# A change to a kernel

A Trainium2 kernel in Tile. Each change is traced through the code before it is run; then its result is given, and at the end why.

## The inputs

From the reference program:

~~~python
D_MODEL = 1024
BATCH = 1
SEQ = 512
DEPTH = 1
CHUNK = 64
EPS = 1e-6
POOL_WINDOWS = (2, 4, 8, 16)
POOL_WIDTH = D_MODEL
POOL_GROUP = POOL_WIDTH // len(POOL_WINDOWS)
LRU_WIDTH = D_MODEL
LRU_BLOCKS = 16
LRU_BLOCK = LRU_WIDTH // LRU_BLOCKS
CONV_WIDTH = 4
LRU_C = 8.0
SB_HEADS = 8
SB_HEAD_DIM = 128
SB_WIDTH = SB_HEADS * SB_HEAD_DIM
Q_BLOCK = 128
N_BRANCH = 3
IN_COLS = POOL_WIDTH + LRU_WIDTH + 3 * SB_WIDTH + N_BRANCH * D_MODEL
D_FF = ((8 * D_MODEL + 3 * 256 - 1) // (3 * 256)) * 256
kernel_name = "hybrid_pool_rglru_stickbreak_block"
_drawn_inputs = setup_inputs
def setup_inputs(seed: int = 0) -> dict:
    key = jax.random.key(seed)
    ks = jax.random.split(key, 24)
    f32 = jnp.float32
    nrm = lambda k, shape, s: jax.random.normal(k, shape, f32) * s
    u = jax.random.uniform(ks[13], (DEPTH, LRU_WIDTH), f32, minval=0.9, maxval=0.999)
    p = u ** (1.0 / LRU_C)
    lru_lambda = jnp.log(p) - jnp.log1p(-p)
    return {
        "x": nrm(ks[0], (BATCH, SEQ, D_MODEL), 1.0),
        "norm_mix": 1.0 + nrm(ks[1], (DEPTH, D_MODEL), 0.02),
        "w_in": nrm(ks[2], (DEPTH, D_MODEL, IN_COLS), D_MODEL ** -0.5),
        "b_gate": nrm(ks[3], (DEPTH, N_BRANCH * D_MODEL), 0.01),
        "w_pool": nrm(ks[4], (DEPTH, len(POOL_WINDOWS), POOL_GROUP, POOL_GROUP), POOL_GROUP ** -0.5),
        "pool_scale": 1.0 + nrm(ks[5], (DEPTH, POOL_WIDTH), 0.1),
        "conv_w": nrm(ks[6], (DEPTH, CONV_WIDTH, LRU_WIDTH), CONV_WIDTH ** -0.5),
        "conv_b": nrm(ks[7], (DEPTH, LRU_WIDTH), 0.01),
        "w_rg": nrm(ks[8], (DEPTH, LRU_BLOCKS, LRU_BLOCK, LRU_BLOCK), LRU_BLOCK ** -0.5),
        "b_rg": nrm(ks[9], (DEPTH, LRU_WIDTH), 0.01),
        "w_ig": nrm(ks[10], (DEPTH, LRU_BLOCKS, LRU_BLOCK, LRU_BLOCK), LRU_BLOCK ** -0.5),
        "b_ig": nrm(ks[11], (DEPTH, LRU_WIDTH), 0.01),
        "lru_lambda": lru_lambda,
        "q_norm": 1.0 + nrm(ks[14], (DEPTH, SB_HEAD_DIM), 0.02),
        "k_norm": 1.0 + nrm(ks[15], (DEPTH, SB_HEAD_DIM), 0.02),
        "w_branch": nrm(ks[16], (DEPTH, N_BRANCH, D_MODEL, D_MODEL), D_MODEL ** -0.5),
        "w_out": nrm(ks[17], (DEPTH, D_MODEL, D_MODEL), D_MODEL ** -0.5),
        "norm_ffn": 1.0 + nrm(ks[18], (DEPTH, D_MODEL), 0.02),
        "w_ffn_gate": nrm(ks[19], (DEPTH, D_MODEL, D_FF), D_MODEL ** -0.5),
        "w_ffn_up": nrm(ks[20], (DEPTH, D_MODEL, D_FF), D_MODEL ** -0.5),
        "w_ffn_down": nrm(ks[21], (DEPTH, D_FF, D_MODEL), D_FF ** -0.5),
    }
def setup_inputs(seed=0):
    import zlib
    import numpy as np
    out = dict(_drawn_inputs(seed))
    spreads = {}
    factors = {'norm_mix': 3.849,
     'b_gate': 8.0,
     'b_rg': 56.405,
     'b_ig': 48.043,
     'q_norm': 8.0,
     'k_norm': 8.0,
     'norm_ffn': 4.571,
     'conv_b': 6.204}
    for name, (base, spread) in spreads.items():
        noise = np.random.default_rng([zlib.crc32(name.encode()), seed]).standard_normal(out[name].shape)
        drawn = base * np.exp(spread * noise) if base else spread * noise
        out[name] = __import__('jax').numpy.asarray(drawn.astype(out[name].dtype))
    for name, factor in factors.items():
        out[name] = (out[name] * factor).astype(out[name].dtype)
    return out
~~~

## The kernel

This version passes the check below. Parts that the changes do not touch are left out, as marked.

~~~python
from contextlib import ExitStack
import concourse.bass as bass
import concourse.tile as tile
from concourse import mybir
from concourse.masks import make_identity
from concourse._compat import with_exitstack
F32 = mybir.dt.float32
F32R = mybir.dt.float32r
BF16 = mybir.dt.bfloat16
AF = mybir.ActivationFunctionType
ALU = mybir.AluOpType
AX = mybir.AxisListType
PSUM = bass.MemoryType.PSUM
P = 128
# ... lines 15 to 29 left out
H = S // 2
AHEAD = 200
PAD = 41
# ... lines 33 to 39 left out
VEC_SIZES = [
    ("norm_mix", 8), ("b_gate", 24), ("pool_scale", 8), ("conv_w", 32), ("conv_b", 8),
    ("b_rg", 8), ("b_ig", 8), ("lru_lambda", 8), ("q_norm", 1), ("k_norm", 1), ("norm_ffn", 8),
]
VOFF = {}
_o = 0
for _n, _s in VEC_SIZES:
    VOFF[_n] = _o
    _o += _s
NV = _o
# ... lines 50 to 55 left out
def layer_kernel(ctx: ExitStack, tc: tile.TileContext, x, xt, vecs, w_in, w_qkv7, w_gate7, w_pool, w_rg, w_ig,
# ... lines 57 to 60 left out
    cst = ctx.enter_context(tc.tile_pool(name="cst", bufs=1))
# ... lines 62 to 78 left out
    def in_order(ap, b=H):
        w = ap.ndim == 3
        if b == H:
            return ap.rearrange("p w (b a) -> p w a b" if w else "p (b a) -> p a b", b=b)
        return ap.rearrange("p (c b a) -> p c a b", a=2, b=b)
    def two(ap, b=H):
        w = ap.ndim == 3
        if b == H:
            return ap.rearrange("p w (a b) -> p w a b" if w else "p (a b) -> p a b", b=b)
        return ap.rearrange("p (c a b) -> p c a b", a=2, b=b)
# ... lines 89 to 103 left out
    def split_w(raw, shape, n, o=0):
# ... lines 105 to 109 left out
        with tc.high_priority(60):
            act(hi, raw, AF.Copy)
            dve.tensor_tensor(lo, raw, hi.bitcast(F32), ALU.subtract)
# ... lines 113 to 122 left out
    def add_gate(br, c):
        add_chunk256(("gate", br, c), w_in, 5120 + br * 1024 + c * 256)
    def add_branch(br, c):
        add_chunk256(("br", br, c), w_branch[br], c * 256)
    def add_pool(g):
        add_chunk256(("pool", g), w_in, g * 256)
    def add_lru(c):
        add_chunk256(("lru", c), w_in, 1024 + c * 256)
# ... lines 131 to 195 left out
    for br in BRANCHES[:2]:
        for c in range(4):
            add_branch(br, c)
# ... lines 199 to 244 left out
    def mm3(ps, lh, ll, rh, rl, start, stop, skip=False, b=H):
        rh, rl = il(rh, b), il(rl, b)
        nc.tensor.matmul(ps, lh, rh, start=start, stop=False, skip_group_check=skip)
        nc.tensor.matmul(ps, lh, rl, start=False, stop=False, skip_group_check=skip)
        nc.tensor.matmul(ps, ll, rh, start=False, stop=stop, skip_group_check=skip)
    def product(a_, b_, ps, half, first, last, ws=(0, 1)):
        for w in ws:
            o = ps[:, w, half * H:(half + 1) * H]
            for k in range(4):
                for n, (a, b) in enumerate(((0, 0), (0, 1), (1, 0))):
                    nc.tensor.matmul(o, a_[a][:, w, k, :], il2(b_[b][:, k, :]),
                                     start=first and n == k == 0,
                                     stop=last and n == 2 and k == 3, skip_group_check=True)
    vt = cst.tile([P, NV], F32, tag="vt", name="vt")
    def vcol(name, i=0):
        o = VOFF[name] + i
        return vt[:, o:o + 1]
    cst.tile([P, PAD], F32, tag="pad", name="pad")
    warm = cst.tile([P, S], BF16, tag="warm", name="warm")
    dve.memset(warm, 1.0)
    idn = cst.tile([P, P], F32, tag="idn", name="idn")
    make_identity(nc, idn)
    ones = cst.tile([P, P], F32, tag="ones", name="ones")
    nc.gpsimd.memset(ones, 1.0)
    mhalf = cst.tile([P, 32], F32, tag="mhalf", name="mhalf")
    nc.gpsimd.memset(mhalf, -0.5)
    def rsqrt(y, ms, n, sfx, t=None, eng=dve):
        if t is None:
            t = cst.tile([P] + list(n), F32, tag="rsq" + sfx[0], name="rsq" + sfx, bufs=2)
        e = mhalf[:, 0:n[0]] if len(n) == 1 else mhalf[:, 0:8].rearrange("p (a b) -> p a b", a=2)
        nc.gpsimd.tensor_tensor(t, ms, e, ALU.pow)
        eng.tensor_tensor(y, t, t, ALU.mult)
        eng.tensor_tensor(y, y, ms, ALU.mult)
        eng.tensor_scalar(y, y, -0.5, 1.5, ALU.mult, ALU.add)
        eng.tensor_tensor(y, y, t, ALU.mult)
    merged = []
    pairs = []
    bg = []
    abg = []
    def nothing():
        pass
    def tick(n=1):
        for _ in range(n):
            if abg:
                abg.pop(0)()
            for _ in range(1 + (len(bg) > 8 and "many" in state)):
                if bg:
                    bg.pop(0)()
    def half_chunk(pss, key, half, rhs, nticks, lo_last=False):
        wh, wl = weights(*key, half)
        if lo_last:
            for lo in range(2):
                for j in range(2):
                    for k in range(4 * half, 4 * half + 4):
                        for w, r in (((wl, 0),) if lo else ((wh, 0), (wh, 1))):
                            nc.tensor.matmul(pss[j], w[:, k % 4, j * P:(j + 1) * P], il(rhs[k][r]),
                                             start=k == 0 and not lo and r == 0,
                                             stop=k == KT - 1 and bool(lo))
            return
        for j in range(2):
            for kk in range(4):
                k = 4 * half + kk
                cs = slice(j * P, (j + 1) * P)
                mm3(pss[j], wh[:, kk, cs], wl[:, kk, cs], rhs[k][0], rhs[k][1],
                    k == 0, k == KT - 1)
            tick(nticks)
    def chunk_psum(key, pool, pair=False):
        nm = "ps_" + "_".join(map(str, key))
        if pool is None:
            return [pmm.tile([P, S], F32, tag="mm", name=nm + f"_{j}") for j in range(2)]
        t = pool.tile([P, 2, S], F32, tag="mm", name=nm)
        return t if pair else [t[:, j, :] for j in range(2)]
    def chan_chunk(key, rhs, nticks=0, pool=None, pair=False):
        pss = chunk_psum(key, pool, pair)
        for half in range(2):
            half_chunk(pss if type(pss) is list else [pss[:, j, :] for j in range(2)], key, half, rhs,
                       nticks)
        return pss
    def merge(br, c, pss, gts):
        for j in range(2):
            if br == BRANCHES[0]:
                if j == 0:
# ... lines 327 to 337 stand in the diff
    gd = {(br, c): dr.tile([2 * P, S], F32, tag=f"gd{br}{c}", name=f"gd{br}{c}")
          for br in range(2) for c in range(4)}
    gd2 = {(cc, j): dr.tile([P, 2, S], F32, tag=f"gd2{cc}{j}", name=f"gd2{cc}{j}")
           for cc in range(2) for j in range(2)}
    yd = [[dr.tile([P, 4, S], F32R, tag=f"yd{p_}{i}", name=f"yd{p_}{i}") for i in range(2)]
          for p_ in "hl"]
    HH = [hp.tile([P, 4, S], F32R, tag=f"HH{i}", name=f"HH{i}") for i in range(2)]
    HL = [hp.tile([P, 4, S], F32R, tag=f"HL{i}", name=f"HL{i}") for i in range(2)]
    hn = [(HH[k // 4][:, k % 4, :], HL[k // 4][:, k % 4, :]) for k in range(KT)]
    qrs = cst.tile([P, 2, 4, 8], F32, tag="qrs", name="qrs")
    qss = cst.tile([P, 4, 8], F32, tag="qss", name="qss")
    invpos = cst.tile([P, 16], F32, tag="invpos", name="invpos")
# ... lines 350 to 355 stand in the diff
        pb = first.enter_context(tc.tile_pool(name="pb", bufs=4, space=PSUM))
        def w4(shape, name, dt=F32):
            return b4(shape, name, "w", dt)
        def t4(shape, name, dt=F32):
            return b4(shape, name, "t", dt)
        wps = pb.tile([P, 2, S], F32, tag="mm", name="warm_ps")
        for i in range(WARM):
            nc.tensor.matmul(wps[:, 0, :], warm[:, 0:P], warm, start=True, stop=True)
        xp = [w4([2, S], f"xt{n}") for n in range(4)]
        xts = [xp[k // 2][:, k % 2, :] for k in range(KT)]
        hu = []
        def load_xt(k):
            nc.sync.dma_start(xts[k], xt[k * P:(k + 1) * P, :])
        def make_h(k):
            t = t4([2, S], f"hu{k}", F32R)
            hh, hl = t[:, 0, :], t[:, 1, :]
            gcol = vcol("norm_mix", k)
            act(hh, xts[k], AF.Copy, scale=gcol)
            dve.scalar_tensor_tensor(hl, xts[k], gcol, hh.bitcast(F32), ALU.mult, ALU.subtract)
            hu.append((hh, hl))
        hi0, lo0 = (t.rearrange("p (a b) -> p a b", a=2) for t in weight_tiles("whi0", "wlo0"))
        raw0 = wp.tile([P, 2, 512], F32, tag="raw", name="raw0")
        ready["first", 0] = hi0, lo0
        src0 = cols(w_in, 0, 2, 5120, 512)
        nc.sync.dma_start(vt, vecs)
        for k in range(2):
            load_xt(k)
            (nc.sync if k else nc.scalar).dma_start(raw0[:, k, :], src0[:, k, :])
            dve.tensor_copy(hi0[:, k, :], raw0[:, k, :])
            dve.tensor_tensor(lo0[:, k, :], raw0[:, k, :], hi0[:, k, :].bitcast(F32), ALU.subtract)
            make_h(k)
        load_xt(2)
        emit_next()
        make_h(2)
        load_xt(3)
        make_h(3)
        load_xt(4)
        emit_next()
        make_h(4)
        for k in range(5, KT):
            load_xt(k)
            make_h(k)
        for i in range(16):
            nc.gpsimd.memset(invpos[:, i:i + 1], 1.0 / (i + 1))
        rx = cst.tile([P, NS], F32, tag="rx", name="rx")
        rbt = b4([2, S], "rb")
        rb = rbt[:, 0, :]
        def input_rms():
            ssq = cst.tile([P, NS, 2], F32, tag="ssqa", name="ssqa")
            ms = cst.tile([P, NS], F32, tag="msa", name="msa")
            for sj in range(NS):
                t = w4([2, 512], f"xs{sj}")
                nc.sync.dma_start(t, x[sj * P:(sj + 1) * P, :].rearrange("p (e c) -> p e c", e=2))
                for ej in range(2):
                    act(t[:, ej, :], t[:, ej, :], AF.Square, accum_out=ssq[:, sj, ej:ej + 1])
            dve.tensor_tensor(ms, ssq[:, :, 0], ssq[:, :, 1], ALU.add)
            dve.tensor_scalar(ms, ms, 1.0 / D, EPS, ALU.mult, ALU.add)
            rsqrt(rx, ms, (NS,), "a")
        def rms_broadcast():
            ps = pb.tile([P, 2, S], F32, tag="mm", name="rbps")[:, 0, :]
            dg = b4([2, S], "dg")
            for s in range(NS):
                d = dg[:, 0, s * P:(s + 1) * P]
                dve.tensor_scalar(d, idn, rx[:, s:s + 1], None, ALU.mult)
                nc.tensor.matmul(ps[:, s * P:(s + 1) * P], ones, d, start=True, stop=True)
            dve.tensor_copy(rb, ps)
        hf = []
        BT = {}
        BQ = {(i, j): (HH[i][:, :, j * H:(j + 1) * H], HL[i][:, :, j * H:(j + 1) * H])
              for i in range(2) for j in range(2)}
        BQ["11"], BQ["21"], BQ["22"] = BQ[0, 0], BQ[1, 0], BQ[1, 1]
        def norm_h(n):
            t = xp[n]
            for kk in range(2):
                k = 2 * n + kk
                dve.scalar_tensor_tensor(t[:, kk, :], xts[k], vcol("norm_mix", k), rb,
                                         ALU.mult, ALU.mult)
            hf.append(t)
            i, ks = n // 2, slice(2 * (n % 2), 2 * (n % 2) + 2)
            act(HH[i][:, ks, :], t, AF.Copy)
            dve.tensor_tensor(HL[i][:, ks, :], t, HH[i][:, ks, :].bitcast(F32), ALU.subtract)
        def hblk(i, j):
            return [hf[2 * i + n][:, :, j * H:(j + 1) * H] for n in range(2)]
        def diff_h(nm, a, sign, b):
            BT[nm] = mp.tile([P, 4, H], F32, tag="m", name=f"h{nm}")
            for o, p_, q_ in zip(halves(BT[nm]), a(), b()):
                if sign > 0:
                    dve.tensor_tensor(o, p_, q_, ALU.subtract)
                else:
                    dve.scalar_tensor_tensor(o, p_, -1.0, q_, ALU.mult, ALU.subtract)
        def split_t(nm):
            h, l = t4([4, H], f"h{nm}h", F32R), t4([4, H], f"h{nm}l", F32R)
            act(h, BT[nm], AF.Copy)
            dve.tensor_tensor(l, BT[nm], h.bitcast(F32), ALU.subtract)
            BQ[nm] = h, l
        def prepare_t():
            return [lambda: diff_h("T1", lambda: hblk(0, 0), 1, lambda: hblk(0, 1)),
                    lambda: diff_h("T2", lambda: halves(BT["T1"]), -1, lambda: hblk(1, 1)),
                    lambda: diff_h("T3", lambda: hblk(1, 1), 1, lambda: hblk(0, 1)),
# ... lines 455 to 460 stand in the diff
            nlam, eb, ex, s2, acc = lt
            dve.tensor_scalar(nlam, lam, -1.0, None, ALU.mult)
            dve.tensor_tensor(ex, nlam, lam, ALU.min)
            nc.gpsimd.memset(eb, 2.718281828459045)
            nc.gpsimd.tensor_tensor(ex, eb, ex, ALU.pow)
            dve.tensor_scalar(s2, ex, 2.0, None, ALU.add)
            dve.reciprocal(s2, s2)
            dve.tensor_tensor(ex, ex, s2, ALU.mult)
            dve.tensor_tensor(s2, ex, ex, ALU.mult)
            dve.tensor_scalar(acc, s2, 1.0 / 17, 1.0 / 15, ALU.mult, ALU.add)
            for n in (13, 11, 9, 7, 5, 3, 1):
                dve.tensor_tensor(acc, acc, s2, ALU.mult)
                dve.tensor_scalar(acc, acc, 1.0 / n, None, ALU.add)
# ... lines 474 to 481 stand in the diff
                o = two(gt[:, j, :])
                g = in_order(pss[j])
# ... lines 484 to 490 stand in the diff
        bigx = cst.tile([P, 8], F32, tag="bigx", name="bigx")
        def load_lru_weights():
            raw = wp.tile([P, 8, P], F32, tag="raw", name="rawl")
            for n, src in enumerate((w_rg, w_ig)):
                bd = src.rearrange("(t two) i j -> two i t j", two=2)
                for n2 in range(2):
                    q, o = LH[n2], LH[(n + n2) % 2]
                    nc.sync.dma_start(raw[q, :, o], bd[n2])
            hi, lo = w4([8, P], "lwh", F32R), w4([8, P], "lwl", F32R)
            act(hi, raw, AF.Copy)
            dve.tensor_tensor(lo, raw, hi.bitcast(F32), ALU.subtract)
            lw["h"], lw["l"] = hi, lo
# ... lines 503 to 508 stand in the diff
            with tc.high_priority(EARLY):
                for j in range(2):
                    dve.tensor_scalar(two(xc[:, j, :]), in_order(pair[:, j, :]), vcol("conv_w", 24 + 2 * c + j),
                                      vcol("conv_b", 2 * c + j), ALU.mult, ALU.add)
            st = lru[c] = {"xc": xc}
            def conv():
                for d in range(1, 4):
                    for j in range(2):
                        x_, u_ = two(xc[:, j, :]), in_order(u[:, j, :])
                        for o, i in ((x_[:, :, d:], u_[:, :, 0:H - d]), (x_[:, 1, 0:d], u_[:, 0, H - d:])):
                            dve.scalar_tensor_tensor(o, i, vcol("conv_w", 8 * (3 - d) + 2 * c + j), o,
                                                     ALU.mult, ALU.add)
            def split():
                st["h"], st["l"] = b4([2, S], f"xch{c}", "b", F32R), b4([2, S], f"xcl{c}", "b", F32R)
                dve.tensor_copy(st["h"], xc)
                dve.tensor_tensor(st["l"], xc, st["h"].bitcast(F32), ALU.subtract)
                st["r"], st["i"] = b4([2, S], f"lr{c}"), b4([2, S], f"li{c}")
            def gates(j):
                ct = 2 * c + j
                ps = pb.tile([P, 2, S], F32, tag="mm", name=f"lg{c}{j}")
                for n, (w, x_) in enumerate((("h", "h"), ("h", "l"), ("l", "h"))):
                    for n2 in range(2):
                        q = LH[n2]
                        nc.tensor.matmul(ps[:, n2, :], lw[w][q, ct, :], il(st[x_][q, j, :]),
# ... lines 533 to 546 stand in the diff
            def both():
                gates(0)
                gates(1)
            return lambda: early(conv), lambda: early(split), both, tanh
        def lru_exp(cs):
            for c in cs:
# ... lines 553 to 564 stand in the diff
            if c < 2:
                dve.tensor_scalar(t, t, -1.0, 1.0, ALU.mult, ALU.add)
            else:
                act(t, t, AF.Identity, scale=-1.0, bias=1.0)
        def lru_input(c):
            e, s_ = lru[c]["r"], lru[c]["s"]
            dve.scalar_tensor_tensor(s_, e, 1.0, s_, ALU.add, ALU.mult)
            dve.tensor_tensor(s_, s_, lru[c]["i"], ALU.mult)
        def lru_scan(c):
            t, s_ = lru[c]["t"], lru[c]["s"]
            h = lru[c]["i"]
            for j in range(2):
                dve.tensor_tensor_scan(h[:, j, :], t[:, j, :], s_[:, j, :], 0.0, ALU.mult, ALU.add)
            lru[c] = h
        def lru_store(c):
            y = lru.pop(c)
            h, l = b4([2, S], f"yh{c}", "b", F32R), y.bitcast(F32R)
            act(h, y, AF.Copy)
            dve.tensor_tensor(l, y, h.bitcast(F32), ALU.subtract)
            for d, t in zip(yd, (h, l)):
                nc.gpsimd.dma_start(d[c // 2][:, 2 * (c % 2):2 * (c % 2) + 2, :], t)
        lru = {}
        pss = [chunk_psum(("gate", 0, c), pb) for c in range(2)]
        for k in range(KT):
            if k % 2 == 0:
                wh, wl = weights("first", k // 2)
            for w, x_ in ((wh, 0), (wl, 0), (wh, 1)):
                for n in range(4):
                    nc.tensor.matmul(pss[n // 2][n % 2], w[:, k % 2, n * P:(n + 1) * P], il(hu[k][x_]),
                                     start=k == 0 and w is wh and x_ == 0,
                                     stop=k == KT - 1 and x_ == 1)
            if k == 3:
                input_rms()
        bg.append(rms_broadcast)
        bg.extend([lambda n=n: norm_h(n) for n in range(4)])
        bg[2:2] = [lambda: gate_store(0, 0, pss[0], False)]
        bg[4:4] = [lambda: gate_store(0, 1, pss[1], False)]
        pss.append(chan_chunk(("gate", 0, 2), hu, 2, pb))
        bg.append(lambda: gate_store(0, 2, pss[2], False))
        bg.extend([lru_constants, load_lru_weights])
        pss.append(chan_chunk(("gate", 0, 3), hu, 2, pb))
        gate_store(0, 3, pss[3], False)
        tick(len(bg))
        def gate1(c):
            gate_store(1, c, chan_chunk(("gate", 1, c), hn, 1, pb), True)
        def step(*fs):
            bg.append(lambda: [f() for f in fs])
        def of(f, c):
            return lambda: f(c)
        c0, s0, g0, t0 = lru_chunk(0)
        step(c0), step(s0), step(), step()
        c1, s1, g1, t1 = lru_chunk(1)
        step(c1), step(s1), step(g0), step(t0)
        c2, s2, g2, t2 = lru_chunk(2)
        step(of(lru_exp, (0,))), step(c2), step(s2), step(g1)
        gate1(0)
        step(of(lru_decay, 0), t1), step(of(lru_exp, (1,))), step(g2), step(of(lru_input, 0))
        c3, s3, g3, t3 = lru_chunk(3)
        step(c3), step(s3), step(of(lru_decay, 1), of(lru_scan, 0)), step(t2, of(lru_input, 1))
        gate1(1)
        step(of(lru_scan, 1)), step(g3, of(lru_store, 0)), step(t3, of(lru_store, 1)), step(of(lru_exp, (2, 3)))
        gate1(2)
        for f, c in ((lru_decay, 2), (lru_decay, 3), (lru_input, 2)):
            step(of(f, c))
        bg.extend(prepare_t())
        gate1(3)
        def rows(t, i, j):
            return qd[t, i][j * H:(j + 1) * H, :].rearrange("(a p) c -> p a c", p=P)
        def store(t, i, j, r):
            nc.gpsimd.dma_start(rows(t, i, j), r)
        def post(t, i, j, r):
            if t < 2:
                sq = b4([2, 512], f"sq{t}{i}{j}")
                if t == 0:
                    act(sq, r, AF.Square)
                    dve.tensor_reduce(qss[:, 2 * j:2 * j + 2, 4 * i:4 * i + 4],
                                      sq.rearrange("p a (b d) -> p a b d", d=HD), AX.X, ALU.add)
                    store(t, i, j, r)
                    return
                s_ = cst.tile([P, 8], F32, tag="ssq", name=f"ssq{t}{i}{j}", bufs=2)
# ... lines 645 to 650 left out
        def post2(t, i, j, r, s_):
            y = cst.tile([P, 8], F32, tag="krs", name=f"krs{i}{j}", bufs=2)
# ... lines 653 to 655 left out
            for n in range(8):
                act(v[:, n, :], v[:, n, :], AF.Copy, scale=y[:, n:n + 1])
# ... lines 658 to 678 left out
        for t in VKQ:
            ps = {}
            r = {}
            def snap(key, src):
                r[key] = b4([2, 512], f"r{t}{key[0]}{key[1]}")
                with tc.high_priority(EARLY):
                    act(two(r[key]), in_order(src), AF.Copy, scale=-1.0 if key[0] else 1.0)
            def final(key, src):
                v = two(r[key])
                dve.tensor_tensor(v, v, in_order(src), ALU.subtract if key[0] else ALU.add)
# ... lines 689 to 715 left out
        def gate_done(cc, j, t, ps):
            v = two2(t)
            dve.tensor_tensor(v, v, in_order2(ps), ALU.add)
            for w in range(2):
                act(t[:, w, :], t[:, w, :], AF.Sigmoid, scale=-1.0 if j else 1.0,
                    bias=vcol("b_gate", 16 + 2 * (2 * cc + w) + j))
# ... lines 722 to 759 left out
    def split_hl(src, nm):
# ... lines 761 to 763 left out
        dve.tensor_tensor(l, src, h.bitcast(F32), ALU.subtract)
        return h, l
    with ExitStack() as mix:
# ... lines 767 to 784 left out
        def load_pool_weights(h):
            raw = wp.tile([P, 4, 256], F32, tag="raw", name=f"rawp{h}")
            nc.sync.dma_start(raw, w_pool[2 * h:2 * h + 2].rearrange("g (k p) c -> p (g k) c", p=P))
            for g in range(2):
# ... lines 789 to 791 left out
                dve.tensor_tensor(lo, r, hi.bitcast(F32), ALU.subtract)
                pool_w[2 * h + g] = (hi, lo)
        def evac_u(ps, name):
            u = slot(name)
            act(two(u), in_order(ps), AF.Copy)
            return u
        def pool_mean(g, j, u):
# ... lines 799 to 808 left out
            dve.scalar_tensor_tensor(u, prev, 1.0 / w, u, ALU.mult, ALU.subtract)
            pool_p.setdefault(g, []).append(split_hl(u, f"p{g}{j}"))
        def pool_back(g, j):
# ... lines 812 to 819 left out
            sc = vcol("pool_scale", 2 * g + j)
            act(two(yh), in_order(ps), AF.Copy, scale=sc)
            dve.scalar_tensor_tensor(two(yl), in_order(ps), sc, two(yh).bitcast(F32), ALU.mult, ALU.subtract)
# ... lines 823 to 828 left out
        def pool_chunk(g):
            pss = chan_chunk(("pool", g), hn, 1)
            us = [evac_u(pss[j], f"up{g}{j}") for j in range(2)]
# ... lines 832 to 835 left out
        def gate_load(br, c):
            gts = [slot_ld(f"g{br}{c}{j}") for j in range(2)]
            for j in range(2):
                nc.sync.dma_start(gts[j], gd[br, c][j * P:(j + 1) * P, :])
            return gts
        def branch(br, c, rhs):
            gts = gate_load(br, c)
            if br == 0:
                tick()
            merge(br, c, chan_chunk(("br", br, c), rhs, 1), gts)
        ysb = {}
        def head_tasks(h):
            g, j = divmod(h, 4)
            hd = slice(j * HD, (j + 1) * HD)
            st = {}
            def load():
                for t in range(3):
                    r = slot_ld(f"at{h}{t}", (NS, HD))
                    nc.sync.dma_start(r, qd[t, g][:, hd].rearrange("(b p) c -> p b c", p=P))
                    st["raw", t] = r
            def trans():
                for t, gcol in ((0, qg), (1, vcol("k_norm"))):
                    pt = paux.tile([P, S], F32, tag="aux", name=f"pq{h}{t}")
                    for s in range(NS):
                        nc.tensor.transpose(pt[:, s * P:(s + 1) * P], st["raw", t][:, s, :], idn)
                    a = slot_r(f"qkh{h}{t}")
                    b = slot_r(f"qkl{h}{t}")
                    act(a, pt, AF.Copy, scale=gcol)
                    dve.scalar_tensor_tensor(b, pt, gcol, a.bitcast(F32), ALU.mult, ALU.subtract)
                    st[t] = (a, b)
            def vsplit():
                a = slot_r(f"vh{h}", (NS, HD))
                b = slot_r(f"vl{h}", (NS, HD))
                act(a, st["raw", 2], AF.Copy)
                dve.tensor_tensor(b, st["raw", 2], a.bitcast(F32), ALU.subtract)
                st["v"] = a, b
            def scores(a):
                z = pz.tile([P, S], F32, tag="z", name=f"z{h}_{a}")
                qh, ql = st[0]
                kh, kl = st[1]
# ... lines 876 to 884 left out
                for i in ZORDER[a]:
                    _, c0, n = ZSEG[i]
                    cs = slice(c0, c0 + n)
                    zs = in_order(z[:, cs], 64)
                    act(two(K[:, cs], 64), zs, AF.Sigmoid, scale=qrs[:, 1, i, h:h + 1])
                    act(two(A[:, cs], 64), zs, AF.Sigmoid, scale=qrs[:, 0, i, h:h + 1])
# ... lines 891 to 895 left out
                st["A", a] = A
            def wtrans():
                for n, (c0, blocks) in enumerate(((0, [(i, 0) for i in range(4)]),
# ... lines 899 to 901 left out
                    for m, (i, k) in enumerate(blocks):
                        a, zc, _ = ZSEG[i]
                        zc += k * P
                        nc.tensor.transpose(pt[:, m * P:(m + 1) * P], st["A", a][:, zc:zc + P], idn)
                    w = len(blocks) * P
                    act(wth[n][:, c0:c0 + w], pt[:, 0:w], AF.Copy)
                    dve.tensor_tensor(wtl[n][:, c0:c0 + w], pt[:, 0:w],
                                      wth[n][:, c0:c0 + w].bitcast(F32), ALU.subtract)
            def yout():
                ps = paux.tile([P, S], F32, tag="aux", name=f"py{h}")
                vh, vl = st["v"]
# ... lines 913 to 918 left out
                act(two(ysb[h], 64), in_order(ps, 64), AF.Copy)
# ... lines 920 to 923 left out
        def split_y(nm, n, hi, lo, src):
            act(hi, src, AF.Copy)
            dve.tensor_tensor(lo, src, hi.bitcast(F32), ALU.subtract)
            BH[nm][n] = hi, lo
        def first_half(n):
# ... lines 929 to 936 left out
            dve.tensor_tensor(v, y[:, 0:H], y[:, H:S], ALU.subtract)
            split_y("S1", n, *(t[:, n, :] for t in V["S1"]), v)
        def second_half(n):
# ... lines 940 to 943 left out
            dve.scalar_tensor_tensor(v, v, -1.0, y[:, H:S], ALU.mult, ALU.subtract)
            split_y("S2", n, *(t[:, 1, :] for t in hl), v)
        def third_part(n):
            y, b = ysb[n + 4], ysb[n][:, H:S]
            hl = [slot_ld(f"B34{p_}{n}", (2, H), F32R) for p_ in "hl"]
            dve.tensor_tensor(b, y[:, H:S], b, ALU.subtract)
            split_y("S3", n, *(t[:, 0, :] for t in hl), b)
            split_y("S4", n, *(t[:, 1, :] for t in hl), y[:, H:S])
        def fourth_part(n):
            y, v = ysb[n + 4], V["f", n // 2][:, n % 2, :]
            t = slot_r(f"B22{n}", (2, H))
            dve.scalar_tensor_tensor(v, v, -1.0, y[:, 0:H], ALU.mult, ALU.subtract)
            split_y("22", n, t[:, 0, :], t[:, 1, :], v)
        def queue_attention():
            at = (0, 2, 3, 4, 6, 8, 11, 13)
            todo = {}
            for h in range(8):
                for p, f in zip(at, head_tasks(h)):
                    todo.setdefault(PERIOD * h + p + (p > 0), []).append(f)
            for n in range(4):
                todo.setdefault(BT0 + 2 * n, []).append(lambda n=n: first_half(n))
                todo.setdefault(PERIOD * (n + 4) + 16, []).append(lambda n=n: second_half(n))
            for p in range(max(todo) + 1):
                abg.append(lambda fs=todo.get(p, ()): [f() for f in fs])
        load_pool_weights(0)
        queue_attention()
        for g in POOL:
            pool_chunk(g)
        queue_pool_back(POOL[3])
        ylru = []
        for i in range(2):
            yhl = [hp.tile([P, 4, S], F32R, tag=f"{t}{i}", name=f"y{t}{i}") for t in ("HH", "HL")]
            for k2 in range(2):
                for t, d in zip(yhl, yd):
                    nc.gpsimd.dma_start(t[:, 2 * k2:2 * k2 + 2, :], d[i][:, 2 * k2:2 * k2 + 2, :])
            ylru += [tuple(t[:, k, :] for t in yhl) for k in range(4)]
        for c in range(4):
            branch(1, c, ylru)
        hstack.close()
        cor = ctx.enter_context(tc.tile_pool(name="cor", bufs=8, side="right", reuse_waits="tile"))
        def corner(shape, name, dt=F32):
            return cor.tile([P] + shape, dt, tag="r", name=name)
        for c in range(4):
            branch(0, c, ypool)
            if c == 2:
                for u in range(2):
                    for nm, buf in (("11", BY), ("21", BX)):
                        buf[u] = corner([2, 4, P], f"bw{u}{nm}")
                        nc.sync.dma_start(buf[u], bsrc(u, nm))
                    nc.gpsimd.dma_start(BX[u], bsrc(u, "22"), accum_op=ALU.add)
        tick(max(len(bg), len(abg)))
        del state["many"]
    pmms.close()
    fp = ctx.enter_context(tc.tile_pool(name="fp", bufs=4, space=PSUM, reuse_waits="tile"))
    for n in range(2):
        nc.vector.memset(fp.tile([P, 2, S], F32, tag="mm", name=f"skip{n}")[:, 0, 0:1], 0.0)
    mt = [None] * KT
    with ExitStack() as third:
        ap2 = third.enter_context(tc.tile_pool(name="ap2", bufs=4, reuse_waits="tile"))
        bg.extend([lambda n=n: third_part(n) for n in range(4)] + [lambda n=n: fourth_part(n) for n in range(4)])
        gts = {}
        for u in range(2):
            for i in range(2):
                gts[u, i] = ap2.tile([P, 2, S], F32, tag="g", name=f"g2{u}{i}")
                for j in range(2):
                    nc.sync.dma_start(gts[u, i][:, j, :], gd2[u, j][:, i, :])
        lo, hi = slice(0, H), slice(H, S)
        plan = {"11": ("Y", 1, True, 0, lo), "12": ("X", 0, False, None, None),
                "S1": ("X", 1, True, 1, hi), "S2": ("Y", 1, False, 0, hi),
                "S3": ("Y", 1, False, 1, lo), "S4": ("X", 1, False, None, None),
                "22": ("Y", 0, False, None, None)}
        bank, snaps = {}, {}
        def merge7(u, i, ps):
            t, g, c = snaps[u, i], gts[u, i], 2 * u + i
            m = pairs[c]
            with tc.high_priority(60):
                if (u, i) in gated:
                    t = g
                    dve.tensor_tensor(two2(t), two2(g), in_order2(ps), ALU.mult)
# ... lines 1023 to 1029 stand in the diff
            for j in range(2):
                mt[2 * c + j] = h[:, j, :], l[:, j, :]
# ... lines 1032 to 1038 stand in the diff
            if (u, z) not in bank:
                bank[u, z] = fp.tile([P, 2, S], F32, tag="mm", name=f"ps_b{z}{u}")
            ps = bank[u, z]
            ah = weights("b7", u, nm)
            b = BH[nm]
            for w in range(2):
                o = ps[:, w, half * H:(half + 1) * H]
                for k in range(4):
                    for n, (x_, y_) in enumerate(((0, 0), (0, 1), (1, 0))):
                        nc.tensor.matmul(o, ah[x_][:, w, k, :], il2(b[k][y_]), start=first_ and n == k == 0,
                                         stop=n == 2 and k == 3, skip_group_check=True)
            if sn is not None:
                if (u, sn) not in snaps:
                    snaps[u, sn] = ap2.tile([P, 2, S], F32, tag="t", name=f"bt{u}{sn}")
                with tc.high_priority(EARLY):
                    act(two2(snaps[u, sn][:, :, ts_]), in_order2(ps[:, :, hi]), AF.Copy,
                        scale=-1.0 if sn and (u, sn) in gated else 1.0)
            if nm in ("S2", "S3") and (u, sn) in gated:
                gate7(u, sn)
            tick()
            if nm == "S4":
                merge7(u, 0, ps)
            if nm == "22":
                merge7(u, 1, ps)
    late.close()
    with ExitStack() as ffn:
        gp = ffn.enter_context(tc.tile_pool(name="gp", bufs=GBUFS))
        def g4(shape, name, dt=F32):
            return gp.tile([P] + shape, dt, tag="g", name=name)
        def small(name, bufs=1, tag=None, dt=F32):
            return gp.tile([P, S], dt, tag=tag or name, name=name, bufs=bufs)
        onesr = cst.tile([P, P], F32R, tag="onesr", name="onesr")
        act(onesr, ones, AF.Copy)
        sqsum = small("sqsum")
        rb2 = small("rb2")
        x1p = {}
        x1 = []
        h2 = []
        for c in range(4):
            xr = g4([2, S], f"xr{c}")
            nc.sync.dma_start(xr, xt[2 * c * P:(2 * c + 2) * P, :].rearrange("(j p) t -> p j t", p=P))
            if c == 0:
                psh = [chunk_psum(("out", n), fp) for n in range(2)]
                for half in range(2):
                    for n in range(2):
                        half_chunk(psh[n], ("out", n), half, mt, 0, n == half == 0)
            pss = psh[c] if c < 2 else chan_chunk(("out", c), mt, pool=fp)
            hh = g4([2, S], f"h2h{c}", F32R)
            hl = g4([2, S], f"h2l{c}", F32R)
            for j in range(2):
                k = 2 * c + j
                if c % 2 == 0:
                    x1p[c // 2, j] = mp.tile([P, 2, S], F32, tag="m", name=f"x1{c}{j}")
                t = x1p[c // 2, j][:, c % 2, :]
                dve.tensor_tensor(two(t), in_order(pss[j]), two(xr[:, j, :]), ALU.add)
                x1.append(t)
                gcol = vcol("norm_ffn", k)
                act(hh[:, j, :], t, AF.Copy, scale=gcol)
                dve.scalar_tensor_tensor(hl[:, j, :], t, gcol, hh[:, j, :].bitcast(F32), ALU.mult,
                                         ALU.subtract)
                h2.append((hh[:, j, :], hl[:, j, :]))
                if k == 0:
                    act(sqsum, t, AF.Square)
                else:
                    sq = small(f"sq2{k}", 2, "sq2")
                    act(sq, t, AF.Square)
                    dve.tensor_tensor(sqsum, sqsum, sq, ALU.add)
        def rms2():
            sh = small("sqh", 2, "sq2", F32R)
            sl = small("sql", 2, "sq2", F32R)
            act(sh, sqsum, AF.Copy)
            dve.tensor_tensor(sl, sqsum, sh.bitcast(F32), ALU.subtract)
            ps = fp.tile([P, 2, S], F32, tag="mm", name="ps_rms2")[:, 0, :]
            nc.tensor.matmul(ps, onesr, sh, start=True, stop=False)
            nc.tensor.matmul(ps, onesr, sl, start=False, stop=True)
            ms = small("ms2", 2, "sq2")
            t = small("rst2", 2, "sq2")
            dve.tensor_scalar(ms, ps, 1.0 / D, EPS, ALU.mult, ALU.add)
            tc.keep_in_program_order(nc.scalar.preload_act_table_set("natural_log_exp_and_others"))
            act(t, ms, AF.Ln)
            act(t, t, AF.Exp, scale=-0.5)
# ... lines 1120 to 1125 left out
        def norm2(k):
            for j in range(2):
# ... lines 1128 to 1131 left out
                dve.scalar_tensor_tensor(b[:, k % 4, :], x1[k][:, js], vcol("norm_ffn", k),
                                         rb2[:, js], ALU.mult, ALU.mult)
        def split_b(nm, key, which=0):
            h, l = g4([4, H], f"B{which}{nm}h", F32R), g4([4, H], f"B{which}{nm}l", F32R)
            act(h, BN[key], AF.Copy)
            dve.tensor_tensor(l, BN[key], h.bitcast(F32), ALU.subtract)
            B[which, nm] = h, l
        def diff_b(nm, x, y):
            BN[nm] = corner([4, H], f"hn{nm}")
            dve.tensor_tensor(BN[nm], BN[x], BN[y], ALU.subtract)
# ... lines 1142 to 1154 left out
        SUMS = {"S2": (("S3", "11", "21", ALU.subtract), ("S2", "22", "S3", ALU.subtract)),
                "S1": (("S1", "21", "22", ALU.add),),
                "S4": (("S4", "12", "S2", ALU.subtract),)}
# ... lines 1158 to 1185 left out
        def split_a(src, n):
# ... lines 1187 to 1190 left out
            dve.tensor_tensor(l, src, h.bitcast(F32), ALU.subtract)
# ... lines 1192 to 1196 left out
        def split_d2(nm, kh, i, j):
            pin = tc.keep_in_program_order if nm not in ("11", "12") else lambda i: None
# ... lines 1199 to 1203 left out
            for n, src in enumerate(ablk(i, kh, j)):
                ns = slice(2 * n, 2 * n + 2)
                act(h[:, ns, :], src, AF.Copy)
                pin(dve.tensor_tensor(l[:, ns, :], src, h[:, ns, :].bitcast(F32), ALU.subtract))
# ... lines 1208 to 1241 left out
        for c in range(NDIRECT):
# ... lines 1243 to 1247 left out
            for j in range(2):
                sg = small(f"sg{c}{j}", 2, "sq2")
                dve.tensor_tensor(two(sg), in_order(pg[j]), two(rb2), ALU.mult)
                act(sg, sg, AF.Silu)
                dve.tensor_tensor(two(sg), two(sg), in_order(pu[j]), ALU.mult)
# ... lines 1253 to 1255 left out
        for c in range(NDIRECT, NF // 2):
            if c == NF // 2 - 1:
                ah, al = g4([2, S], "ah", F32R), g4([2, S], "al", F32R)
                act(ah, acts[0], AF.Copy)
                dve.tensor_tensor(al, acts[0], ah.bitcast(F32), ALU.subtract)
# ... lines 1261 to 1303 left out
        def in_place(dst, sign, op, other):
            return [lambda kh=kh: [tc.keep_in_program_order(
# ... lines 1306 to 1312 left out
        LATER = {"11": both("12", 1, 0)[1:] + in_place((0, 0), 1.0, ALU.subtract, (0, 1)) + both("S1", 0, 0),
                 "12": in_place((0, 0), -1.0, ALU.subtract, (1, 1)) + both("S2", 0, 0),
                 "S1": in_place((0, 1), -1.0, ALU.add, (1, 1)) + both("S3", 0, 1),
                 "S2": both("S4", 1, 1) + in_place((0, 0), -1.0, ALU.subtract, (1, 0)),
                 "S3": both("22", 0, 0)}
        for e in range(2):
# ... lines 1319 to 1323 left out
            for j in range(4):
# ... lines 1325 to 1328 left out
                if j % 2:
                    with tc.high_priority(EARLY):
                        for t, d in zip(x1[m - 1:m + 1], pds[m - 1:m + 1]):
                            dve.tensor_tensor(two(t), in_order(d), two(t), ALU.add)
# ... lines 1333 to 1347 left out
        def add(q, i, ts_, z, ss):
            t, ps = two2(x1p[q, i][:, :, ts_]), in_order2(XY[q, z][:, :, ss])
            dve.tensor_tensor(t, t, ps, ALU.subtract if i else ALU.add)
        def piece(nm, q, use, ps, half, first, last, ws=(0, 1)):
# ... lines 1352 to 1360 left out
        for nm in DORDER:
# ... lines 1362 to 1364 left out
            for q in range(2):
                if (nm, q) == ("22", 1):
                    make_d(len(dsets))
                    for w, ps in enumerate((XY[1, "y"], XY[0, "x"])):
# ... lines 1369 to 1372 left out
                        dve.tensor_tensor(t, t, in_order2(ps[:, ws, lo]), ALU.subtract)
# ... lines 1374 to 1426 left out
~~~

## The check

Each version is built for the chip and then run in the instruction-level simulator with its race detector on. The run must end, and the outputs must be finite and agree with the reference within bounds. A version can fail by a data race, a semaphore race, a deadlock, NaN or inf, wrong values, a read of memory that it has not written, or a refusal by the build. The simulator fills memory that was never written with NaN and refuses most reads of bytes that still belong to an earlier tile. Tile gives a tile its slot at its first write; tiles of one tag take their slots in the order in which the code first writes them, while other ready work may be reordered; a deadlock over slots is found when the kernel is built.

## Change 1, to the kernel above

~~~diff
--- before.py
+++ after.py
@@ -327,11 +327,11 @@
                     pair = mp.tile([P, 2, S], F32, tag="m", name=f"m{c}")
                     pairs.append(pair)
                 m = pair[:, j, :]
-                dve.tensor_tensor(two(m), in_order(pss[j]), two(gts[j]), ALU.mult)
+                dve.scalar_tensor_tensor(two(m), two(gts[j]), 1.0, in_order(pss[j]), ALU.add, ALU.mult)
                 merged.append(m)
             else:
                 m = merged[2 * c + j]
-                dve.tensor_tensor(two(gts[j]), in_order(pss[j]), two(gts[j]), ALU.mult)
+                dve.scalar_tensor_tensor(two(gts[j]), two(gts[j]), 1.0, in_order(pss[j]), ALU.add, ALU.mult)
                 dve.tensor_tensor(m, m, gts[j], ALU.add)
     qd = {(t, i): dr.tile([S, 512], F32, tag=f"qd{t}{i}", name=f"qd{t}{i}")
           for t in range(3) for i in range(2)}
@@ -350,6 +350,8 @@
     qg = cst.tile([P, 1], F32, tag="qg", name="qg")
     cpos = cst.tile([P, 8], F32, tag="cpos", name="cpos")
     cneg = cst.tile([P, 8], F32, tag="cneg", name="cneg")
+    bhalf = cst.tile([P, 16], F32, tag="bhalf", name="bhalf")
+    brg = cst.tile([P, 8], F32, tag="brg", name="brg")
     with ExitStack() as first:
         ap0 = first.enter_context(tc.tile_pool(name="ap0", bufs=1))
         pools["ap0"] = ap0
@@ -455,6 +457,7 @@
                     lambda: diff_h("T4", lambda: halves(BT["T2"]), -1, lambda: hblk(1, 0)),
                     lambda: split_t("T2"), lambda: split_t("T1"), lambda: split_t("T3"), lambda: split_t("T4")]
         def lru_constants():
+            dve.tensor_scalar(bhalf, vt[:, VOFF["b_gate"]:VOFF["b_gate"] + 16], 0.5, None, ALU.mult)
             dve.tensor_scalar(qg, vcol("q_norm"), QSCALE, None, ALU.mult)
             lam = vt[:, VOFF["lru_lambda"]:VOFF["lru_lambda"] + 8]
             lt = [cst.tile([P, 8], F32, tag=f"lt{i}", name=f"lt{i}") for i in range(5)]
@@ -474,8 +477,9 @@
             dve.tensor_tensor(acc, acc, ex, ALU.mult)
             dve.tensor_scalar(nlam, nlam, 0.0, 0.5, ALU.max, ALU.mult)
             dve.tensor_tensor(acc, acc, nlam, ALU.add)
-            dve.tensor_scalar(cpos, acc, 8.0, None, ALU.mult)
-            dve.tensor_scalar(cneg, acc, -16.0, None, ALU.mult)
+            dve.tensor_scalar(cpos, acc, 4.0, None, ALU.mult)
+            dve.tensor_scalar(cneg, acc, -8.0, None, ALU.mult)
+            dve.tensor_scalar(brg, vt[:, VOFF["b_rg"]:VOFF["b_rg"] + 8], 0.5, None, ALU.mult)
         def gate_store(br, c, pss, scaled):
             gt = b4([2, S], f"gt{br}{c}")
             for j in range(2):
@@ -484,7 +488,7 @@
                 if not scaled:
                     dve.tensor_tensor(o, g, two(rb), ALU.mult)
                     g = o
-                act(o, g, AF.Sigmoid, bias=vcol("b_gate", 8 * br + 2 * c + j))
+                act(o, g, AF.Tanh, scale=0.5, bias=bhalf[:, 8 * br + 2 * c + j:8 * br + 2 * c + j + 1])
             nc.gpsimd.dma_start(gd[br, c].rearrange("(j p) t -> p j t", p=P), gt)
         lw = {}
         LH = (slice(0, 64), slice(64, 128))
@@ -503,6 +507,7 @@
             big = vecs[:, VOFF["b_ig"]:VOFF["b_ig"] + 8]
             for n2 in range(2):
                 nc.sync.dma_start(bigx[LH[1 - n2], :], big[LH[n2], :])
+            dve.tensor_scalar(bigx, bigx, 0.5, None, ALU.mult)
         def lru_chunk(c):
             pair = chan_chunk(("lru", c), hn, 1, pb, True)
             u, xc = pair, b4([2, S], f"xc{c}")
@@ -533,14 +538,15 @@
                                          start=n == 0, stop=n == 2)
                 for n2 in range(2):
                     q, o = LH[n2], LH[1 - n2]
-                    act(two(st["r"][q, j, :]), in_order(ps[q, n2, :]), AF.Sigmoid, bias=vcol("b_rg", ct)[q, :])
-                    act(two(st["i"][q, j, :]), in_order(ps[o, n2, :]), AF.Sigmoid, bias=bigx[o, ct:ct + 1])
+                    act(two(st["r"][q, j, :]), in_order(ps[q, n2, :]), AF.Tanh, scale=0.5, bias=brg[q, ct:ct + 1])
+                    act(two(st["i"][q, j, :]), in_order(ps[o, n2, :]), AF.Tanh, scale=0.5, bias=bigx[o, ct:ct + 1])
             def tanh():
                 st["t"] = b4([2, S], f"lt{c}")
-                dve.tensor_tensor(st["i"], st["i"], xc, ALU.mult)
+                dve.scalar_tensor_tensor(st["i"], st["i"], 1.0, xc, ALU.add, ALU.mult)
                 for j in range(2):
                     ct = 2 * c + j
-                    act(st["t"][:, j, :], st["r"][:, j, :], AF.Tanh, scale=cpos[:, ct:ct + 1])
+                    act(st["t"][:, j, :], st["r"][:, j, :], AF.Tanh, scale=cpos[:, ct:ct + 1],
+                        bias=cpos[:, ct:ct + 1])
             def early(f):
                 with tc.high_priority(240):
                     f()
@@ -553,12 +559,10 @@
                 for j in range(2):
                     r = lru[c]["r"][:, j, :]
                     ct = 2 * c + j
-                    e = act(r, r, AF.Exp, scale=cneg[:, ct:ct + 1])
-                    if c >= 2:
-                        tc.keep_in_program_order(e)
+                    act(r, r, AF.Exp, scale=cneg[:, ct:ct + 1], bias=cneg[:, ct:ct + 1])
             for c in cs:
                 lru[c]["s"] = b4([2, S], f"ls{c}")
-                act(lru[c]["s"], lru[c]["t"], AF.Sqrt)
+                act(lru[c]["s"], lru[c]["t"], AF.Sqrt, scale=0.25)
         def lru_decay(c):
             e, t = lru[c]["r"], lru[c]["t"]
             dve.scalar_tensor_tensor(t, e, 1.0, t, ALU.add, ALU.mult)
@@ -1023,7 +1027,7 @@
                 else:
                     dve.tensor_tensor(two2(t), two2(t), in_order2(ps), ALU.add)
                     dve.tensor_tensor(t, t, g, ALU.mult)
-                dve.tensor_tensor(m, m, t, ALU.subtract if i else ALU.add)
+                dve.scalar_tensor_tensor(m, m, 0.5, t, ALU.mult, ALU.subtract if i else ALU.add)
             h, l = corner([2, S], f"mth{c}", F32R), corner([2, S], f"mtl{c}", F32R)
             act(h, m, AF.Copy)
             dve.tensor_tensor(l, m, h.bitcast(F32), ALU.subtract)
@@ -1032,7 +1036,7 @@
         gated = [(0, 0), (0, 1), (1, 0)]
         def gate7(u, i):
             t, m = snaps[u, i], pairs[2 * u + i]
-            dve.tensor_tensor(t, t, gts[u, i], ALU.mult)
+            dve.scalar_tensor_tensor(t, t, 2.0, gts[u, i], ALU.mult, ALU.mult)
             nc.gpsimd.dma_start(m, t, accum_op=ALU.add)
         for u, nm in BORDER:
             z, half, first_, sn, ts_ = plan[nm]
~~~

### Trace

1. The diff, in order.
- `merge`: both multiplies become `(gts + 1) * pss`, on SBUF gate tiles and PSUM.
- Two new `cst` tiles: `bhalf` [128,16] and `brg` [128,8], each with its own tag.
- `lru_constants`: writes `bhalf` and `brg`, and halves the constants in `cpos` and `cneg`.
- `gate_store`: Sigmoid becomes Tanh, scale 0.5, bias a `bhalf` column.
- `load_lru_weights`: halves `bigx` in place.
- `gates`: both activations become Tanh with `brg` and `bigx` biases.
- `tanh`: `(i + 1) * xc`, and a `cpos` bias on the Tanh.
- `lru_exp`: a `cneg` bias, the program-order pin removed, Sqrt scale 0.25.
- `merge7`: `0.5 * m` plus or minus t. `gate7`: factor 2.0.

2. Algebra of the mixer gates. sigmoid(z) = 0.5(1 + tanh(z/2)). The stored gate is g' = tanh(0.5*z + 0.5*b), so `(gts + 1) * pss` is 2*sigmoid*pss for branches 0 and 1. After both, m holds twice the old sum. In `merge7`, `0.5 * m` restores it. The third gate, in `gate_done`, is still `AF.Sigmoid` with its own bias, so its t needs no factor there. Where `gate7` accumulates into m before the halving, t must be doubled, and `dve.scalar_tensor_tensor(t, t, 2.0, gts[u, i], ALU.mult, ALU.mult)` does that. For (1,1), which is not in `gated`, the whole product is added in `merge7` at weight 1. The scaling closes for all four (u,i).

3. Sign in `merge7` with i = 1: `ALU.subtract` as the second operator gives 0.5*m - t, as before. For i = 0, 0.5*m + t. Closed.

4. Algebra of the LRU. r' = 2*sigmoid - 1. The old tanh argument was 8*acc*sigmoid; the new one is 4*acc*r' + 4*acc, the same number. The old exponent was -16*acc*sigmoid; the new one is -8*acc*r' - 8*acc, again the same. The input gate is `(i + 1) * xc` = 2*sigmoid*xc. sqrt(0.25*t) = 0.5*sqrt(t), and `lru_input` multiplies (e + 1)*s by i, so 0.5 and 2 cancel. `lru_decay` reads t and e, both unchanged in value. Closed.

5. Bias halves for r and i. `brg` is 0.5 times `b_rg` over 8 columns, and `ct` = 2c+j runs 0..7. `bigx` is loaded by two DMAs over both partition halves, then halved by `dve.tensor_scalar(bigx, bigx, 0.5, None, ALU.mult)`; the same tile carries the dependency. Are both written in program order before `gates` reads them? `bg.extend([lru_constants, load_lru_weights])` precedes the fourth gate chunk, and `tick(len(bg))` empties the list before `lru_chunk(0)` and its steps. Both are written by then; closed for these two.

6. Does the same hold for `bhalf`? Its only printed writer is in `lru_constants`: `dve.tensor_scalar(bhalf, vt[:, VOFF["b_gate"]:...+16], 0.5, None, ALU.mult)`. Its readers are the `gate_store` calls. The old bias was `vcol("b_gate", ...)` out of `vt`, loaded at the start by `nc.sync.dma_start(vt, vecs)`, so the old reader had no dependence on `lru_constants`.

7. The queue by hand. After the first gate matmuls: `bg.append(rms_broadcast)`, then four `norm_h`: [rms, n0, n1, n2, n3]. `bg[2:2]` inserts the first store: [rms, n0, gs00, n1, n2, n3]. `bg[4:4]` inserts the second: [rms, n0, gs00, n1, gs01, n2, n3]. Seven entries, no `lru_constants`.

8. Next is `pss.append(chan_chunk(("gate", 0, 2), hu, 2, pb))`. `half_chunk` runs for 2 halves, each with 2 values of j and `tick(2)`, so 8 ticks. Each tick pops at least one entry. Tick 1 runs rms, tick 2 n0, tick 3 `gate_store(0, 0, pss[0], False)`, tick 4 n1, tick 5 `gate_store(0, 1, pss[1], False)`, ticks 6 and 7 the last two norms, tick 8 finds nothing. All seven are traced while `lru_constants` is not yet appended.

9. Then `bg.append(lambda: gate_store(0, 2, pss[2], False))`, and only afterwards `bg.extend([lru_constants, load_lru_weights])`. In the next `chan_chunk` tick 1 runs `gate_store(0, 2)` and tick 2 runs `lru_constants`. So `gate_store(0, 0)`, `(0, 1)` and `(0, 2)` read `bhalf` columns 0 and 1, 2 and 3, 4 and 5 before any write. `gate_store(0, 3)`, called directly after the chunk, and branch 1 (columns 8..15) come after the write.

10. Could the scheduler put the write first? Tile derives dependencies from the access history in the order in which the instructions are traced. A read traced before a write is at most a write-after-read, which holds the write back behind the read; it never turns into a read-after-write. Could an earlier printed line write `bhalf`? The tile is new, has its own tag in `cst` with one buffer, and the diff contains one write. Nothing fills it earlier.

11. What the read meets: at the first `act(o, g, AF.Tanh, scale=0.5, bias=bhalf[:, 0:1])` the tile has not been written at all, so it has not even been given a slot, which comes at its first write. The access is to unwritten memory. If it did execute, the bytes would be NaN, unless another tile's data lay there. Both are a read of a never-written tile first; a NaN in the gate would be its consequence.

12. Remaining places. `merge` has two tensor inputs, one SBUF and one PSUM; the Trainium skill's PSUM page bars a VectorE instruction only from taking two tensor inputs out of PSUM. Bias pointers are [P,1] columns, or 64-partition slices whose partition halves match the activation's input (`bigx[o]` with `ps[o]`, `brg[q]` with `ps[q]`). The removed pin on the Exp for c >= 2 only fixed issue order; the data dependencies r to e and t to s remain through the tiles. The `ls` tiles are still first written in the same order. Growth of 96 bytes per partition before padding is small.

13. Weighing. The rescaling is consistent throughout, and the other new constants are written ahead of their readers. The one fault is certain on every schedule: three `gate_store` calls read `bhalf` ahead of its only writer. That read of unwritten memory comes before any NaN or wrong value can reach an output, so the forecast is a failure by such a read.

Verdict before the run: it reads memory that it has not written, or goes out of bounds (chance of passing: 3 in 100).

### Result

The version read memory that it had not written, or went out of bounds.

~~~text
RuntimeError: Attempt to read data for sbuf tensor bhalf_114 (id: 21) accessed memory that's uninitialized
~~~

## Trying a fix

Steps 6 to 11 found this fault: `bhalf_114` is the tile `bhalf`, read by `gate_store(0, 0)` through `gate_store(0, 2)` before `lru_constants` writes it. The repair must trace that write ahead of the queued stores; just before `bg.append(rms_broadcast)`, `vt` is already loaded.

~~~diff
--- before.py
+++ after.py
@@ -458,5 +458,4 @@
                     lambda: split_t("T2"), lambda: split_t("T1"), lambda: split_t("T3"), lambda: split_t("T4")]
         def lru_constants():
-            dve.tensor_scalar(bhalf, vt[:, VOFF["b_gate"]:VOFF["b_gate"] + 16], 0.5, None, ALU.mult)
             dve.tensor_scalar(qg, vcol("q_norm"), QSCALE, None, ALU.mult)
             lam = vt[:, VOFF["lru_lambda"]:VOFF["lru_lambda"] + 8]
@@ -600,4 +599,5 @@
             if k == 3:
                 input_rms()
+        dve.tensor_scalar(bhalf, vt[:, VOFF["b_gate"]:VOFF["b_gate"] + 16], 0.5, None, ALU.mult)
         bg.append(rms_broadcast)
         bg.extend([lambda n=n: norm_h(n) for n in range(4)])
~~~

The one write of all 16 `bhalf` columns now precedes every `gate_store`, so each Tanh bias has a true dependency on it. `vt` is traced as loaded earlier, and no tile or instruction is added. The rescaling algebra closes, and `brg`, `bigx`, `cpos` and `cneg` precede their readers. What remains is a fault hidden behind the first: rounding in the new Tanh forms, or slot order after the removed pin. Both look unlikely. Chance of passing: 87 in 100.

The patched version passed the check.

The pass confirms that writing `bhalf` ahead of the queued stores removes the unwritten read, and that no second failure was hidden behind it in the simulator; the patched version was not run on a chip. The patch cures the fault. It moves one instruction, keeps the whole rescaling and adds no order beyond the write before its reads. The removed pin was not tested alone.

## Why change 1 failed

Before the change the bias came straight from `vt`, whose load `nc.sync.dma_start(vt, vecs)` is traced at the start, so the position of `lru_constants` did not matter to `gate_store`.

Rule, from the code and the message: a tile's read must follow its write in traced order, and the simulator refuses most reads of bytes never written, an activation's bias among them.

A chip would be harmed too (not run): the activation adds its bias operand to the scaled input, so branch 0's first three gate chunks would take whatever those bytes held.

The trace in hindsight. The cause was reached. Steps 7 to 9 decided it, and they hold on a recount: two stores run inside the chunk of eight ticks, and the third is popped one tick before `lru_constants`. The `many` doubling in `tick` was not weighed; it needs more than eight entries, and the queue holds seven, so the count stands. Step 2 rested on the left-out definition of `two2` only for layout. The patched version keeps the rescaling, which settles the algebra of steps 2 to 5 within the check's bounds, and the removed pin of step 12 in the simulator only.

To carry over. When a constant that was read from an early-loaded tile is replaced by a derived tile, expand the deferred work queue tick by tick and confirm that the closure writing the derived tile is traced before the first closure that reads it.
